# A change to a kernel

A Trainium2 kernel in Tile. Each change is traced through the code before it is run; then its result is given, and at the end why.

## The inputs

From the reference program:

~~~python
D_MODEL = 2048
BATCH = 1
SEQ = 256
DEPTH = 1
PLE_DIM = 256
D_FF = 5632
RET_HEADS = 8
RET_DK = 128
RET_DV = 256
RET_CHUNK = 128
RET_THETA = 10000.0
ATT_HEADS = 16
ATT_KV_HEADS = 4
ATT_DH = 64
WINDOW = 128
ATT_BLOCK = 128
ROPE_THETA = 500000.0
ROPE_DIMS = ATT_DH // 4
LN_EPS = 1e-5
GN_EPS = 1e-5
RET_QK = RET_HEADS * RET_DK
RET_V = RET_HEADS * RET_DV
ATT_Q = ATT_HEADS * ATT_DH
ATT_KV = ATT_KV_HEADS * ATT_DH
IN_SIZES = (RET_QK, RET_QK, RET_V, RET_V, ATT_Q, ATT_KV, ATT_KV, D_MODEL, D_MODEL)
D_IN = sum(IN_SIZES)
SPLIT_POINTS = tuple(int(v) for v in np.cumsum(IN_SIZES)[:-1])
kernel_name = "hybrid_retention_swa_sink_macaron_deepnorm"
_drawn_inputs = setup_inputs
def setup_inputs(seed: int = 0) -> dict:
    key = jax.random.key(seed)
    ks = jax.random.split(key, 20)
    f32 = jnp.float32
    beta = (8.0 * DEPTH) ** -0.25
    def nrm(k, shape, scale):
        return jax.random.normal(k, shape, f32) * scale
    x = jax.random.normal(ks[0], (BATCH, SEQ, D_MODEL), f32)
    p = jax.random.normal(ks[1], (DEPTH, BATCH, SEQ, PLE_DIM), f32)
    offset = jax.random.randint(ks[2], (BATCH, 1), 0, 4096, dtype=jnp.int32)
    positions = offset + jnp.arange(SEQ, dtype=jnp.int32)[None, :]
    ln_g = 1.0 + nrm(ks[3], (DEPTH, 4, D_MODEL), 0.02)
    ln_b = nrm(ks[4], (DEPTH, 4, D_MODEL), 0.02)
    w_ffn1_gu = nrm(ks[5], (DEPTH, D_MODEL, 2 * D_FF), D_MODEL ** -0.5)
    w_ffn1_down = nrm(ks[6], (DEPTH, D_FF, D_MODEL), beta * D_FF ** -0.5)
    w_in = nrm(ks[7], (DEPTH, D_MODEL, D_IN), D_MODEL ** -0.5)
    ret_gn_g = 1.0 + nrm(ks[8], (DEPTH, RET_V), 0.02)
    att_sinks = nrm(ks[9], (DEPTH, ATT_HEADS), 1.0)
    w_ret_out = nrm(ks[10], (DEPTH, RET_V, D_MODEL), RET_V ** -0.5)
    w_att_out = nrm(ks[11], (DEPTH, ATT_Q, D_MODEL), ATT_Q ** -0.5)
    w_mix_out = nrm(ks[12], (DEPTH, D_MODEL, D_MODEL), beta * D_MODEL ** -0.5)
    w_ffn2_gu = nrm(ks[13], (DEPTH, D_MODEL, 2 * D_FF), D_MODEL ** -0.5)
    w_ffn2_down = nrm(ks[14], (DEPTH, D_FF, D_MODEL), beta * D_FF ** -0.5)
    w_ple_gate = nrm(ks[15], (DEPTH, D_MODEL, D_MODEL), D_MODEL ** -0.5)
    w_ple_proj = nrm(ks[16], (DEPTH, PLE_DIM, D_MODEL), beta * PLE_DIM ** -0.5)
    return {"x": x, "p": p, "positions": positions, "ln_g": ln_g, "ln_b": ln_b,
            "w_ffn1_gu": w_ffn1_gu, "w_ffn1_down": w_ffn1_down, "w_in": w_in,
            "ret_gn_g": ret_gn_g, "att_sinks": att_sinks, "w_ret_out": w_ret_out,
            "w_att_out": w_att_out, "w_mix_out": w_mix_out, "w_ffn2_gu": w_ffn2_gu,
            "w_ffn2_down": w_ffn2_down, "w_ple_gate": w_ple_gate, "w_ple_proj": w_ple_proj}
def setup_inputs(seed=0):
    import zlib
    import numpy as np
    out = dict(_drawn_inputs(seed))
    spreads = {}
    factors = {}
    for name, (base, spread) in spreads.items():
        noise = np.random.default_rng([zlib.crc32(name.encode()), seed]).standard_normal(out[name].shape)
        drawn = base * np.exp(spread * noise) if base else spread * noise
        out[name] = __import__('jax').numpy.asarray(drawn.astype(out[name].dtype))
    for name, factor in factors.items():
        out[name] = (out[name] * factor).astype(out[name].dtype)
    return out
~~~

## The kernel

This version passes the check below. Parts that the changes do not touch are left out, as marked.

~~~python
from contextlib import ExitStack
import concourse.bass as bass
import concourse.tile as tile
from concourse import mybir
from concourse._compat import with_exitstack
from concourse.masks import make_identity
F32 = mybir.dt.float32
F32R = mybir.dt.float32r
I32 = mybir.dt.int32
U16 = mybir.dt.uint16
AF = mybir.ActivationFunctionType
ALU = mybir.AluOpType
PSUM = bass.MemoryType.PSUM
P = 128
S = 256
# ... lines 16 to 21 left out
LN_EPS = 1e-5
GN_EPS = 1e-5
KD = D // P
KF = FF // P
HELD_MIX = 4
FRONT = 6
WARM = 19
BUSY = 12, 2
FRONT_PAIRS = 3
HELD_PAIRS = 2, 3
# ... lines 32 to 36 left out
SEVEN_DOWN = (6, 7, 8, 9)
# ... lines 38 to 42 left out
def layer(ctx: ExitStack, tc: tile.TileContext, io):
    nc = tc.nc
    sync, act, dve, pool, pe = nc.sync, nc.scalar, nc.vector, nc.gpsimd, nc.tensor
    const = ctx.enter_context(tc.tile_pool(name="const", bufs=1))
    big = ctx.enter_context(tc.tile_pool(name="big", bufs=1))
    slots = ctx.enter_context(tc.tile_pool(name="slots", bufs=SLOTS))
    small = ctx.enter_context(tc.tile_pool(name="small", bufs=3))
    dram = ctx.enter_context(tc.tile_pool(name="dram", bufs=1, space=bass.MemoryType.DRAM))
    psum = ctx.enter_context(tc.tile_pool(name="psum", bufs=8, space=PSUM))
    def bank(name):
        return psum.tile([P, 512], F32, tag="ps", name=name)
    def banks(name):
        return [bank(name + str(j)) for j in range(2)]
    def slot(shape, dt, name):
        return slots.tile(shape, dt, tag="slot", name=name)
# ... lines 58 to 61 left out
        name, at = key[0], key[1:]
# ... lines 63 to 75 left out
        def __init__(self, key, pieces=1, queue=None):
# ... lines 77 to 188 left out
        for j, (key, _) in enumerate(items):
# ... lines 190 to 217 left out
    def fill(must=False):
        while True:
# ... lines 220 to 225 left out
            first = loaded[0] if loaded else plan[0] if plan else None
# ... lines 227 to 250 left out
    def take(key):
        if not ready:
            fill(True)
        u = ready.pop(0)
        assert u.key == key, (u.key, key)
        return u
    def done(u):
        room["used"] -= u.keeps
        fill()
    def slots_for_weights(n, ahead=45, far=90):
        room.update(slots=n, ahead=ahead, far=far)
# ... lines 262 to 266 left out
    def run_side(n=1):
        for _ in range(n):
            if side:
                side.pop(0)()
        if lazy and next(lazy[0], "end") == "end":
            lazy.pop(0)
# ... lines 273 to 302 left out
    def features_out(groups, n_k, rhs, before=None):
# ... lines 304 to 308 left out
    class Sum:
        def __init__(self, ap, n):
            self.ap, self.n, self.left = ap, n, n
        def add(self, left, right):
            (ah, al), (bh, bl) = left, right
            o = self.ap
            if len(bh.shape) == 3:
                o = o.rearrange("p (g n) -> p g n", g=2)
            first = self.left == self.n
            self.left -= 1
            pe.matmul(o, al, bh, start=first, stop=False)
            pe.matmul(o, ah, bh, start=False, stop=False)
            pe.matmul(o, ah, bl, start=False, stop=self.left == 0)
    def half_of(a, t):
        return tuple(x[:, t * P : (t + 1) * P] for x in a)
    def tokens_chunk(chunk, k0, lhs, sums, ts, kks=(0, 1)):
        for kk in kks:
            for t in ts:
                sums[t].add(half_of(lhs(k0 + kk), t), chunk.columns(kk))
    def tokens_out(key, n_k, lhs, ps, n=512, before=None):
        nk = 1024 // n
        sums = [Sum(ps[t][:, :n], n_k) for t in range(2)]
        for c in range(n_k // nk):
            if before is not None:
                before(c)
            u = take(key + (c,))
            tokens_chunk(u.chunk, c * nk, lhs, sums, (0, 1), range(nk))
            done(u)
            run_side()
    def block_units(units, keys):
        for kind, p in units:
            if kind in "PT":
                plan.extend((Transferred if kind == "T" and n else Single)(keys(n, p)) for n in range(2))
            else:
                plan.append((Seven if kind == "S" else Prepared)(keys(0, p), keys(1, p)))
    def block(name, units, keys, lhs, forms, sums, fold, before=None, extra=None):
# ... lines 345 to 347 left out
        for j, (kind, p) in enumerate(units):
# ... lines 349 to 362 left out
            steps = [
# ... lines 364 to 366 left out
            if p == sevens[-1]:
                steps = [steps[j] for j in (0, 3, 5, 4, 1, 2, 6)]
# ... lines 369 to 379 left out
        raw = slot([P, 8, P], F32, "sums")
# ... lines 381 to 394 left out
    def forms_of(parts, name):
        hi, lo = (slot([P, 8, P], F32R, name + w) for w in "hl")
        return seven_forms(whole(parts, name + "w"), hi, lo)
    def units_of(order, sevens, ahead=()):
        sevens, ahead = list(sevens), list(ahead)
        plain = [p for p in range(KD // 2) if p not in sevens + ahead]
        of = {"S": sevens, "D": ahead, "P": plain, "T": plain}
        return [(kind, of[kind].pop(0)) for kind in order]
    def block_sums(ps, units, n_k):
        s = sum(kind == "S" for kind, p in units)
        return [[Sum(ps[t][n], n_k - (2 * s if t and n else s)) for n in range(2)] for t in range(2)]
    def seven_common(p1, p6, p7, q5):
        e, w = slot([P, 2, 512], F32, "eve"), slot([P, 2, 512], F32, "evw")
        act.copy(e[:, 0], p1)
        dve.tensor_tensor(w[:, 0], e[:, 0], p6, ALU.add)
        dve.tensor_tensor(e[:, 1], w[:, 0], p7, ALU.add)
        dve.tensor_tensor(w[:, 0], q5, w[:, 0], ALU.subtract)
        dve.tensor_tensor(w[:, 1], q5, e[:, 1], ALU.subtract)
# ... lines 413 to 417 left out
    def plan_tokens(key, n_k, nk=2):
        for c in range(n_k // nk):
            plan.append(Single(key + (c,)))
    def paired_out(key, n_k, lhs, ps, before=None):
        sums = [Sum(ps[t], n_k) for t in range(2)]
        for c in range(n_k // 2):
            if before is not None and c % 2 == 0:
                before(c // 2)
            u = take(key + (c,))
            tokens_chunk(u.chunk, 2 * c, lhs, sums, (0, 1))
            done(u)
            run_side()
    def held_out(steps, lhs, sums, of_columns, first_done, between, calm=2):
        kept = []
        for j, (key, k0, n) in enumerate(steps):
            u = take(key)
            kept.append(u)
            tokens_chunk(u.chunk, k0, lhs, [sums[t][n] for t in range(2)], (0,))
            if calm:
                room["ahead"] -= u.time
                room["far"] -= u.time
                quiet(j >= len(steps) - calm)
            fill()
            run_side()
            of_columns(0, j)
        first_done()
        for j, (key, k0, n) in enumerate(steps):
            for kk in range(2):
                tokens_chunk(kept[j].chunk, k0, lhs, [sums[t][n] for t in range(2)], (1,), (kk,))
                between(2 * j + kk + 1)
            done(kept[j])
            of_columns(1, j)
    def rsqrt(dst, var, n, eps):
        v = small.tile([P, 2, n], F32, tag=f"nv{n}", name="nv")
# ... lines 452 to 455 left out
        s = small.tile([P, n], I32, tag=f"ns{n}", name="ns", bufs=2)
        dve.tensor_scalar(s, v[:, 0].bitcast(I32), 1, None, ALU.logical_shift_right)
        y = small.tile([P, n], I32, tag=f"ny{n}", name="ny", bufs=2)
        dve.tensor_scalar(y, s, -1.0, float(0x5F3759DF - 2**31), ALU.mult, ALU.add)
        def square(cur, w, name):
            b = small.tile([P, n], F32, tag=f"nb{n}", name=name)
# ... lines 462 to 469 left out
        q = small.tile([P, n], F32, tag=f"nq{n}", name="nq")
        dve.scalar_tensor_tensor(q, h, 10.0 / 3.0, h, ALU.subtract, ALU.mult)
        y1 = small.tile([P, n], F32, tag=f"nc{n}", name="ncur")
        dve.scalar_tensor_tensor(y1, q, 5.0, y0, ALU.add, ALU.mult)
        b = square(y1, v[:, 1], "nb")
        dve.scalar_tensor_tensor(dst, b, 3.0, y1, ALU.subtract, ALU.mult)
    def ln_vectors(i):
        out = []
        for name in ("ln_g", "ln_b"):
            for hf in range(2):
                v = slot([P, 1024], F32, f"{name}{i}_{hf}")
                sync.dma_start(
                    v, io[name][0, i : i + 1, hf * 1024 : (hf + 1) * 1024].broadcast_to([P, 1024])
                )
                out.append(v)
        return out[:2], out[2:]
    def ln_stats(stats, i, t, eps):
        mv = small.tile([P, 2], F32, tag="mv", name=f"mv{i}{t}")
        dve.bn_aggr(mv, stats.rearrange("p a b -> p (a b)"))
        rstd = small.tile([P, 1], F32, tag="rstd", name=f"rstd{i}{t}")
        rsqrt(rstd, mv[:, 1:2], 1, eps)
        return mv, rstd
    def ln_stats_by_root(stats, i, t, eps, between):
        mv = small.tile([P, 2], F32, tag="mv", name=f"mv{i}{t}")
        dve.bn_aggr(mv, stats.rearrange("p a b -> p (a b)"))
        root = small.tile([P, 1], F32, tag="nq1", name="nroot")
        act.activation(root, mv[:, 1:2], AF.Sqrt, bias=roots[eps], scale=4.0)
        v = small.tile([P, 1], F32, tag="nb1", name="nv")
        dve.tensor_scalar(v, mv[:, 1:2], eps, -4.0, ALU.add, ALU.mult)
        between(mv)
        cur = small.tile([P, 1], F32, tag="nc1", name="ncur")
        dve.reciprocal(cur, root)
        b = small.tile([P, 1], F32, tag="nh1", name="nb")
        dve.tensor_scalar(b, cur, cur, v, ALU.mult, ALU.mult)
        rstd = small.tile([P, 1], F32, tag="rstd", name=f"rstd{i}{t}")
# ... lines 505 to 508 left out
    def ln_center(y, t, mv, g, k0, nk):
        x = y[k0 // 4][:, t, k0 % 4 * P : (k0 % 4 + nk) * P]
        at = slice(k0 % 8 * P, (k0 % 8 + nk) * P)
        dve.scalar_tensor_tensor(x, x, mv[:, 0:1], g[k0 // 8][:, at], ALU.subtract, ALU.mult)
    def ln_scale(y, t, rstd, b, k0, nk):
        x = y[k0 // 4][:, t, k0 % 4 * P : (k0 % 4 + nk) * P]
        at = slice(k0 % 8 * P, (k0 % 8 + nk) * P)
# ... lines 516 to 519 left out
    def ln_turn(y, t, i, new, k0, nk, keep=None):
        ps = bank(f"lnps{i}{t}{k0}").rearrange("p (a b) -> p a b", a=4)[:, :nk]
        for j in range(nk):
            k = k0 + j
            pe.transpose(ps[:, j, :], y[k // 4][:, t, k % 4 * P : (k % 4 + 1) * P], ident)
        if keep is not None:
            full = keep[:, k0 % 4 : k0 % 4 + nk, t * P : (t + 1) * P]
            act.copy(full, ps)
            ps = full
        dst = new[:, k0 : k0 + nk, :]
        split(dst[:, :, t * P : (t + 1) * P], dst[:, :, S + t * P : S + (t + 1) * P], ps)
    class Norm:
# ... lines 532 to 555 left out
        def more(self, t, c):
            ln_normal(self.y, t, *self.mvr[t], *self.vectors, 4 * c, 4)
        def turn(self, t, c):
            args = self.y, t, self.i, self.new
            if c < 3 and (t, c + 1) != self.put_off:
                self.more(t, c + 1)
# ... lines 562 to 567 left out
        def follow(self, n, events):
            while events and events[0][0] == n:
                what = events.pop(0)[1]
                if what == "sums":
                    self.normal(1)
                elif what == "make":
                    make_next()
                elif what == "more":
# ... lines 576 to 581 stand in the diff
        def run(self, steps, lhs, events, blks=(), calm=2):
            self.vectors = vectors.pop()
            table_of(AF.Sqrt)
            self.new = big.tile([P, KD, 512], F32R, tag="ht", name=f"ht{self.i}")
            per = len(steps) // len(self.cols)
            self.turned, events = [], list(events)
            def of_columns(t, j):
                if (j + 1) % per == 0 and (t or j + 1 < len(steps)):
                    if t:
                        self.behind.append(j // per)
                    else:
                        self.columns(t, j // per)
            held_out(steps, lhs, self.sums, of_columns, lambda: self.normal(0), lambda n: self.follow(n, events), calm)
# ... lines 595 to 600 stand in the diff
                    sync.dma_start(self.away[c], self.y[c])
        def first(self, steps, lhs, sums, events):
            kept, events = [], list(events)
            for j, (key, k0, n) in enumerate(steps):
                u = take(key)
                kept.append(u)
                tokens_chunk(u.chunk, k0, lhs, [sums[t][n] for t in range(2)], (0,))
                fill()
                self.follow(j + 1, events)
            for j, (key, k0, n) in enumerate(steps):
# ... lines 611 to 617 stand in the diff
        for t in range(2):
            dve.bn_stats(stats[:, t, col, :], y[col][:, t])
    def load_columns(src, col, name):
        v = slot([P, 2, 512], F32, f"{name}{col}")
        sync.dma_start(v, src[col])
        return v
    pp = {}
    p_raws, p_parts, vectors = [], [], []
    def load_for_norm(i):
        vectors.append(ln_vectors(i))
# ... lines 628 to 635 left out
    def put_by(blks, between):
        pt = p_parts.pop()
        lhs = lambda k: (pt[:, k, :S], pt[:, k, S:])
        done_blks = []
        for j, blk in enumerate(blks):
            u = take(("w_pp", blk, 0))
            ps = banks(f"pp{blk}")
            sums = [Sum(b, 2) for b in ps]
            for t in range(2):
                tokens_chunk(u.chunk, 0, lhs, sums, (t,))
                if t:
                    done(u)
                between(2 * j + t + 1)
            done_blks.append((blk, ps))
        for blk, ps in done_blks:
            v = slot([P, 2, 512], F32, f"pps{blk}")
            for t in range(2):
                act.copy(v[:, t], ps[t])
            pp[blk] = dram.tile([P, 2, 512], F32, name=f"ppd{blk}")
            sync.dma_start(pp[blk], v)
    ident = const.tile([P, P], F32, name="ident")
    make_identity(nc, ident)
# ... lines 658 to 666 left out
    ht = big.tile([P, KD, 512], F32R, tag="ht", name="xt")
# ... lines 668 to 676 left out
    def rotary_table(nm):
# ... lines 678 to 689 left out
        dve.tensor_scalar(n, n, MAGIC, None, ALU.subtract)
        dve.tensor_scalar(na, n, 1.0 / 2048.0, MAGIC, ALU.mult, ALU.add)
        dve.tensor_scalar(na, na, MAGIC, 2048.0, ALU.subtract, ALU.mult)
        dve.tensor_tensor(nb, n, na, ALU.subtract)
# ... lines 694 to 711 left out
    def gu_units(name, j):
        if j == 0:
            return [("P", p) for p in range(KD // 2)]
        if name == "f2" and j in AHEAD:
            if j > 4:
                return units_of("PSDSSDSP", SEVEN, AHEAD[j])
            return units_of(*(("PPSDSDSP", SEVEN[:3]) if j % 2 else ("PPSSDSSP", SEVEN)), AHEAD[j])
        return units_of("PTSSTSST" if j >= LATE[name] else "PTSSPSST", SEVEN)
    def gu_keys(name, j):
        return lambda n, p: (name + "_gu", j, n, p)
    def down_units(n_held):
        first = [("P", p) for p in range(2 * SEVEN_DOWN[0])]
# ... lines 724 to 729 left out
        while sevens or plain:
            for kind, of in (("S", sevens), ("P", plain)):
                if of:
                    first.append((kind, of.pop(0)))
# ... lines 734 to 739 left out
        return first, second + [("P", p) for p in rest[:-n_held]], rest[-n_held:]
    def down_keys(name, b):
        return lambda n, p: (name + "_down", 2 * b + n, p)
    def plan_ffn(name):
        for j in range(KF // 4):
            block_units(gu_units(name, j), gu_keys(name, j))
        first, second, held = down_units(HELD_PAIRS[name == "f2"])
        block_units(first, down_keys(name, 0))
        block_units(second, down_keys(name, 1))
        plan.extend(Single(down_keys(name, 1)(n, p)) for n in range(2) for p in held)
    def along(n, job):
        while len(side) <= n:
            side.append(idle)
        at = side[n]
        side[n] = job if at is idle else lambda: (at(), job())
    def words_of(x, name):
        n = x.shape[1]
        parts = slot([P, 2, n], U16, name + "w")
        words = x.bitcast(U16).rearrange("p (n w) -> p w n", w=2)
        for w in range(2):
            act.copy(parts[:, w], words[:, w])
        return parts
    def turn_words(parts, name):
        n = 2 * parts.shape[2] // P
        turns = slot([P, n, P], U16, name + "t")
        sync.dma_start_transpose(turns, parts.rearrange("p w n -> p (w n)"))
        return turns
    def join_words(raw, turns):
        words = raw.bitcast(U16).rearrange("p k (t n w) -> p w k t n", t=2, w=2)
        turns = turns.rearrange("p (w t k) n -> p w k t n", w=2, t=2)
        for w in range(2):
            act.copy(words[:, w], turns[:, w])
    def ffn(name, i, ht, norm, keep, residual, keepers, away):
        if i == 0:
            slots_for_weights(9)
        rhs = lambda k: (ht[:, k, :S], ht[:, k, S:])
        raws = []
        made = {}
        def forms(p):
            return made[p // 2](p % 2)
        def turned(j, v):
            parts = words_of(v.rearrange("p t n -> p (t n)"), f"{name}{j}")
            later(3, lambda: turn(j, parts))
        def turn(j, parts):
            turns = turn_words(parts, f"{name}{j}")
            later(4, lambda: join(j, turns))
        def join(j, turns):
            raw = slot([P, 4, S], F32, f"{name}a{j}")
            raws.append(raw)
            join_words(raw, turns)
        acts = {}
        def convert(g):
            hi, lo = (slot([P, 4, S], F32R, f"{name}a{w}{g}") for w in "hl")
            act.copy(hi, raws[g])
            along(0, lambda: dve.tensor_tensor(lo, raws[g], hi, ALU.subtract))
            acts[g] = hi, lo
        for j in range(KF // 4):
            extra = seven_banks(f"{name}{j}") if j and j % 2 == 0 else None
            pg, pu = banks(f"{name}g{j}"), banks(f"{name}u{j}")
            units = gu_units(name, j)
            n_of = {(0, 0): KD, (0, 1): KD, (1, 0): KD, (1, 1): KD}
            for kind, p in units:
                if kind not in "PT":
                    for at in ((0, 0), (0, 1), (1, 0)):
                        n_of[at] -= 1
                    n_of[1, 1] -= 2
            sums = [[Sum((pg, pu)[n][t], n_of[t, n]) for n in range(2)] for t in range(2)]
            got = []
            if norm is not None and j == 0:
# ... lines 809 to 815 stand in the diff
                u += offset
                if j == 0 and norm is None and u % 2 == 0:
                    first_chunk(u // 2)
                    if u == 6:
                        slots_for_weights(24)
                    if u == 2:
                        load_constants()
                if j == 0 and u == 7:
                    for g in sorted({p // 2 for p in SEVEN}):
                        hi, lo = (slot([P, 8, P], F32R, f"{name}f{w}{g}") for w in "hl")
                        made[g] = seven_forms(keep[g], hi, lo)
                    if name == "f2":
                        g = AHEAD[1][0] // 2
                        made[g] = forms_of([ht[:, 4 * g : 4 * g + 4, :]], f"{name}f{g}")
                if name == "f2" and j in AHEAD and u == 0:
                    slots_for_weights(AHEAD_SLOTS - j)
                if j == KF // 4 - 1 and u in (4, 6):
                    convert(u // 2 - 2)
            block(f"{name}{j}", units, gu_keys(name, j), rhs, forms, sums, lambda *a: got.extend(seven_common(*a)), before, extra)
            if got:
                g, v = got
                for x, ps in ((g, pg), (v, pu)):
# ... lines 838 to 840 left out
                later(1, lambda g=g, v=v: dve.tensor_tensor(v, g, v, ALU.mult))
            else:
                v = slot([P, 2, 512], F32, f"{name}v{j}")
                for t in range(2):
                    act.activation(v[:, t], pg[t], AF.Silu)
                for t in range(2):
                    dve.tensor_tensor(v[:, t], v[:, t], pu[t], ALU.mult)
            later(3, lambda j=j, v=v: turned(j, v))
        stats = small.tile([P, 2, 4, 6], F32, tag="stats", name=name + "st", bufs=1)
        def others(n, ahead=45):
            slots_for_weights(SLOTS - 4 - n - (2 if lazy else 0), ahead, max(90, ahead + 12))
        lhs = lambda k: tuple(a[:, k % 4, :] for a in acts[k // 4])
        y = {}
        space = big.tile([P, 2 * len(SEVEN_DOWN), 8, P], F32R, tag="ht", name=name + "forms")
        made = {}
        first, second, held = down_units(HELD_PAIRS[name == "f2"])
        n_of = {}
        for b, units in enumerate((first, second + [("P", p) for p in held])):
# ... lines 859 to 866 left out
        def before_unit(u):
# ... lines 868 to 871 left out
            if u % 2 == 0:
                if 2 <= u < 2 + 2 * len(SEVEN_DOWN):
                    at = u // 2 - 1
                    made[SEVEN_DOWN[at]] = seven_forms(raws[SEVEN_DOWN[at]], space[:, 2 * at], space[:, 2 * at + 1])
                if g < KF // 4:
                    convert(g)
            if u in (11, 12):
                y[u - 11] = load_columns(residual, u - 11, name + "y")
        pn = [banks(f"{name}d{n}") for n in range(2)]
        sums = [[Sum(pn[n][t], n_of[0][t, n]) for n in range(2)] for t in range(2)]
        block(f"{name}d0", first, down_keys(name, 0), lhs, forms, sums, fold(0), before_unit)
# ... lines 883 to 889 left out
        for at, (kind, p) in enumerate(second + [("P", p) for p in held]):
            last[p // 2] = at
        def before_unit(u):
            others(2 * sum(at >= u for at in last.values()) + (4 if u < 12 else 9), 45 if u < len(second) - 5 else last_ahead)
            if u in (11, 12):
                y[u - 9] = load_columns(residual, u - 9, name + "y")
# ... lines 896 to 900 left out
        pt_ = [banks(f"{name}e{t}") for t in range(2)]
        sums = [[Sum(pt_[t][n], n_of[1][t, n]) for n in range(2)] for t in range(2)]
        block(f"{name}d1", second, down_keys(name, 1), lhs, forms, sums, fold(1), before_unit)
        slots_for_weights(27, last_ahead, last_ahead + 24)
        steps = [(down_keys(name, 1)(n, p), 2 * p, n) for n in range(2) for p in held]
        def combine(sl, p):
            dve.tensor_tensor(sl, sl, p, ALU.add)
        norm = Norm((2, 3), sums, combine, y, stats, i, 4 * LN_EPS, keepers, away, (0, 3))
        if i < 2:
            events = ((8, (0, 0)), (10, (0, 1)), (11, (0, 2)), (12, "make"), (12, "make"), (12, "sums"))
            norm.run(steps, lhs, events, (0, 1), 4)
        else:
            norm.run(steps, lhs, ((9, (0, 0)), (11, (0, 1))))
        return norm
    def joined(ps, name, dst=None):
        lo = half(name + "lo")
        v = half(name + "v") if dst is None else dst
        for f in range(2):
            act.copy(lo[:, f], ps[f][:, S:])
# ... lines 920 to 922 left out
        q = joined(ps, name)
        qs = half(name + "sh")
        dve.stream_shuffle(qs, q, shuffle)
        c, s = (v[:, None, :].broadcast_to([P, 2, S]) for v in (cos, sin))
        dve.tensor_tensor(q, q, c, ALU.mult)
        dve.tensor_tensor(qs, qs, s, ALU.mult)
        dve.tensor_tensor(dst, q, qs, ALU.add)
    SH_R = [(i + 16) % 32 for i in range(32)]
# ... lines 931 to 943 stand in the diff
        for grp in range(8, 16, 2):
            plan_tokens(("w_in_f2", grp), KD)
        plan_tokens(("w_av",), KD, nk=4)
        for grp in (20, 16, 17, 18, 19):
            plan_features([("w_in_f", grp)], KD)
        for grp in range(21, 29, 2):
            plan_tokens(("w_in_f2", grp), KD)
        for b in range(2):
            block_units(GATE_UNITS, gate_keys(b))
        for j in range(0, 8, 2):
            plan_tokens(("w_att2", j), KD // 2)
        for b in range(2):
            block_units(RET_UNITS, ret_keys(b))
        for blk in range(4):
            plan_tokens(("w_mix", blk), KD)
    def later(n, job):
        for j in range(n):
            if len(side) <= j:
                side.append(idle)
        side.insert(n, job)
    def mixers(ht, norm, residual, keepers, away):
        cos_r, sin_r = trig["r"]
        rhs = lambda k: (ht[:, k, :S], ht[:, k, S:])
        both_halves = lambda k: ht[:, k, :]
# ... lines 968 to 972 left out
        made = {}
        forms = lambda p: made[p // 2](p % 2)
        def mixer_block(name, units, keys, lhs):
            ps = [banks(name + w) for w in "ab"]
            got = []
            block(name, units, keys, lhs, forms, block_sums(ps, units, KD), lambda *a: got.extend(seven_common(*a)))
            for n in range(2):
                for t in range(2):
                    dve.tensor_tensor(got[n][:, t], got[n][:, t], ps[t][n], ALU.add)
            return got
        def values(blk, ps):
            hi, lo = (slot([P, 2, 512], F32R, f"rv{w}{blk}") for w in "hl")
            if isinstance(ps, list):
                for t in range(2):
                    split(hi[:, t], lo[:, t], ps[t])
# ... lines 988 to 1012 stand in the diff
        made.clear()
        slots_for_weights(14)
        lazy.append(rotary_table("a"))
        lazy.append(sums_ahead(ahead[0:2], 2, 2))
        for j in range(4):
            bank(f"pass{j}")
        rq[:] = [slot([P, 4, S], F32, f"rq{j}") for j in range(2)]
        rk[:] = [slot([P, 4, S], F32, f"rk{j}") for j in range(2)]
        for grp in range(8):
            ps = banks(f"rqk{grp}")
# ... lines 1023 to 1049 left out
        def ret2(h):
            def f():
# ... lines 1052 to 1062 left out
                st = small.tile([P, 2, 6], F32, tag="gst", name=f"gst{h}")
                mv = small.tile([P, 2, 2], F32, tag="gmv", name=f"gmv{h}")
# ... lines 1065 to 1069 left out
        def ret2b(h):
            def f():
                ps, mv = keep.pop(("m", h))
                rs = small.tile([P, 2], F32, tag="grs", name=f"grs{h}")
                rsqrt(rs, mv[:, :, 1], 2, GN_EPS)
                o = half(f"ron{h}")
                for t in range(2):
                    dve.tensor_scalar(
                        o[:, t], ps[:, t, :DV], mv[:, t, 0:1], rs[:, t : t + 1], ALU.subtract, ALU.mult
# ... lines 1079 to 1086 left out
        def ret3(h):
            def f():
                parts = slot([P, 2, 1024], U16, f"rw{h}")
                for e in range(2):
                    o = keep.pop(("o", h + e)).rearrange("p t n -> p (t n)").bitcast(U16)
                    words = o.rearrange("p (n w) -> p w n", w=2)
                    for w in range(2):
                        act.copy(parts[:, w, 512 * e : 512 * e + 512], words[:, w])
                along(3, lambda: ret3b(h, parts))
            return f
        def ret3b(h, parts):
            turns = turn_words(parts, f"r{h}").rearrange("p (w h t e) n -> p h w e t n", w=2, h=2, t=2)
            raw = slot([P, 2, 2, S], F32, f"rraw{h}")
            def join(e):
                words = raw[:, e].bitcast(U16).rearrange("p e (t n w) -> p w e t n", t=2, w=2)
                for w in range(2):
                    act.copy(words[:, w], turns[:, e, w])
            along(4, lambda: join(0))
            along(5, lambda: (join(1), ret3c(h, raw[:, 0])))
            along(6, lambda: ret3c(h + 1, raw[:, 1]))
        def ret3c(h, x):
            ret_t[h] = slot([P, 2, 512], F32R, f"rett{h}")
            for e in range(2):
# ... lines 1110 to 1112 left out
                dve.scalar_tensor_tensor(lo, x[:, e], gk, hi, ALU.mult, ALU.subtract)
        both = lambda a, b: lambda: (a(), b())
        def two_heads(h, at=0):
            steps = (
# ... lines 1117 to 1119 left out
            for j, step in enumerate(steps):
                along(at + j, step)
        two_heads(0)
        lazy.append(sums_ahead(ahead[2:5], 2, 3))
        for h in range(0, HR, 2):
            ps = banks(f"rg{h}")
# ... lines 1126 to 1132 left out
            along(0, ret2c(h))
            along(1, ret2c(h + 1))
            along(2, ret3(h))
# ... lines 1136 to 1139 left out
        ps = banks("av")
        tokens_out(("w_av",), KD, rhs, ps, n=256)
        for t in range(2):
            dve.tensor_copy(akv[:, 2 + t, :], ps[t][:, :S])
        def attention_features(grp):
            j = grp - 16
            ps = banks(f"aqk{j}")
# ... lines 1147 to 1151 left out
        assert not side
        att_t = []
        def att1(m):
            def f():
                c = m // 4
                q, k = aq[c][:, m % 4, :], akv[:, c, :]
                ps = banks(f"as{m}")
# ... lines 1159 to 1163 left out
                mx = small.tile([P, 2, 2], F32, tag="amx", name=f"amx{m}")
# ... lines 1165 to 1171 left out
                nm = small.tile([P, 2, 2], F32, tag="anm", name=f"anm{m}")
                dve.tensor_scalar(nm, mx, -1.0, None, ALU.mult)
                es = small.tile([P, 2, 2], F32, tag="aes", name=f"aes{m}")
                dve.tensor_tensor(es, skb, mx, ALU.subtract)
                keep["a", m] = s, nm, es
            return f
        def att1b(m):
            def f():
                s, nm, es = keep["a", m]
                act.activation(es, es, AF.Exp)
                sm = small.tile([P, 2, 2], F32, tag="asm", name=f"asm{m}")
# ... lines 1183 to 1210 left out
        def att2c(m):
            def f():
                turns = keep.pop(("t", m)).rearrange("p (w k) n -> p w (k n)", w=2)
# ... lines 1214 to 1219 left out
        def att3(m):
            def f():
# ... lines 1222 to 1233 left out
                for e in range(2):
                    r = slice(e * DH, (e + 1) * DH)
                    act.copy(d[r, :S], ps[e][r, :S])
                    dve.tensor_tensor(d[r, S:], ps[e][r, :S], d[r, :S], ALU.subtract)
            return f
        at = [[] for _ in range(40)]
        for m in range(8):
            for j, part in ((0, att1), (1, att1b), (2, att1c), (4, att2), (6, att2b), (9, att2c), (11, att3)):
                at[4 * m + j].append(part(m))
# ... lines 1243 to 1245 left out
        slots_for_weights(14)
        lazy.append(sums_ahead(ahead[5:7], 0, 2))
        sig = []
        for j in range(4):
            if j == 3:
                slots_for_weights(18)
            def before(c, j=j):
                if c == 0 and j >= 2:
                    g = j - 2
                    made[g] = forms_of([ht[:, 4 * g : 4 * g + 4, :]], f"gaf{g}")
            ps = banks(f"gt{j}")
            paired_out(("w_in_f2", 21 + 2 * j), KD, rhs, ps, before)
            sig.append(slot([P, 2, 512], F32, f"sig{j}"))
            for t in range(2):
                act.copy(sig[-1][:, t], ps[t])
        assert not side
        slots_for_weights(22)
# ... lines 1263 to 1269 left out
        def turned(v, kk):
# ... lines 1271 to 1273 left out
            for j in range(2):
                for t in range(2):
                    pe.transpose(ps[:, j, t * P : (t + 1) * P], v[:, t, (kk + j) * P : (kk + j + 1) * P], ident)
            split(mt[:, :, :S], mt[:, :, S:], ps)
        def by_words(n):
            parts = words_of(sig[n].rearrange("p t n -> p (t n)"), f"mx{n}")
            along(3, lambda: by_turns(n, parts))
        def by_turns(n, parts):
            turns = turn_words(parts, f"mx{n}")
            raw = slot([P, 4, S], F32, f"mxraw{n}")
            along(4, lambda: join_words(raw, turns))
            along(5, lambda: [mixed(raw[:, e : e + 2]) for e in (0, 2)])
# ... lines 1286 to 1289 left out
        slots_for_weights(14)
        lazy.append(sums_ahead(ahead[7:8], 0, 2))
        for j in range(4):
            v = sig[4 + j]
            act.activation(v, v, AF.Sigmoid)
            pa = banks(f"ma{j}")
# ... lines 1296 to 1298 left out
            if j == 1:
                made[0] = forms_of(ret_t[:2], "mrf")
                slots_for_weights(20)
        for b in range(2):
# ... lines 1303 to 1309 left out
            if b == 0:
                for n in range(2):
                    along(1 + n, lambda n=n: by_words(n))
                continue
            side.append(idle)
            side.extend(lambda v=v, kk=kk: turned(v, kk) for v in sig[2 * b : 2 * b + 2] for kk in (0, 2))
        stats = small.tile([P, 2, 4, 6], F32, tag="stats", name="mixst", bufs=1)
        def combine(sl, p):
            dve.scalar_tensor_tensor(sl, sl, ALPHA, p, ALU.mult, ALU.add)
        lhs = lambda k: of_pairs(mix_t, k)
        slots_for_weights(16)
        lazy.append(sums_ahead(ahead[8:], 3, 2))
        for blk in range(3):
            if blk == 2:
                load_for_norm(1)
            ps = banks(f"mo{blk}")
            y[blk] = load_columns(residual, blk, "mixy")
            tokens_out(("w_mix", blk), KD, lhs, ps)
# ... lines 1328 to 1330 left out
        y[3] = load_columns(residual, 3, "mixy")
        ps = banks("mo3")
        sums = [[Sum(ps[t], KD)] for t in range(2)]
        make_for_norm()
        first = KD // 2 - HELD_MIX
        slots_for_weights(26, 112, 160)
        for c in range(first):
            u = take(("w_mix", 3, c))
            tokens_chunk(u.chunk, 2 * c, lhs, [sums[t][0] for t in range(2)], (0, 1))
            done(u)
            run_side()
        steps = [(("w_mix", 3, c), 2 * c, 0) for c in range(first, KD // 2)]
        norm = Norm((3,), sums, combine, y, stats, 1, LN_EPS, keepers, away, (0, 2))
        norm.run(steps, lhs, ((8, (0, 0)), (10, (0, 1)), (10, "sums"), (11, "make"), (12, "make")), (2, 3), 4)
        return norm
    def embedding(ht, norm, y):
        stats = small.tile([P, 2, 4, 6], F32, tag="stats", name="plst", bufs=1)
        def finish(blk, ps, sg, t, pieces=1):
            sl = y[blk][:, t]
            n = 512 // pieces
            for at in (slice(j * n, j * n + n) for j in range(pieces)):
                act.activation(sg[:, t, at], ps[:, at], AF.Sigmoid)
            for at in (slice(j * n, j * n + n) for j in range(pieces)):
                dve.tensor_tensor(sg[:, t, at], sg[:, t, at], pp[blk][:, t, at], ALU.mult)
            dve.scalar_tensor_tensor(sl, sl, ALPHA, sg[:, t], ALU.mult, ALU.add)
            dve.bn_stats(stats[:, t, blk, :], sl)
# ... lines 1357 to 1361 left out
        def rows_of_vectors():
            for c0, n in ((0, 1024), (1024, 512)):
                raw = slot([P, n], F32, f"lnraw{c0}")
                pool.memset(raw[:96], 0.0)
                for j, name in enumerate(("ln_b", "ln_g")):
# ... lines 1367 to 1369 left out
                act.copy(v[:96], raw[:96])
                dve.tensor_tensor(v[32:64], raw[32:64], v[32:64], ALU.subtract)
                for c in range(n // 512):
                    vectors_by_row[(c0 + 512 * c) // 512] = v[:66, 512 * c : 512 * c + 512]
        def scale(blk):
            sl = y[blk][:, 1]
            dve.tensor_tensor(sl, sl, g[blk // 2][:, blk % 2 * 512 : blk % 2 * 512 + 512], ALU.mult)
            v = slot([P, 2, 512], F32R, f"yg{blk}")
            split(v[:, 0], v[:, 1], sl)
            scaled[blk] = v
        def last_half():
            ps = {blk: bank(f"pln{blk}") for blk in range(3)}
            for blk in range(3):
                for e in range(2):
                    pe.matmul(ps[blk], ident_r, scaled[blk][:, e], start=e == 0, stop=False)
            spare = bank("plw")
            def busy(n):
                for _ in range(n):
                    pe.matmul(spare, ident_r, scaled[0][:, 0], start=True, stop=True)
            busy(BUSY[0])
            finish(3, pgs[1], sg, 1, 2)
            mv, rstd = ln_stats_by_root(stats[:, 1], 3, 1, LN_EPS, lambda mv: None)
            sm = two_rows.rearrange("p (a b) -> p a b", b=32)
# ... lines 1393 to 1398 left out
            pe.transpose(pt[:96, :P], two_rows, ident)
            busy(BUSY[1])
            st = small.tile([96, P], F32R, tag="plnst", bufs=1, name="plnst")
            act.copy(st, pt[:96, :P])
            last, at = y[3][:, 1], slice(512, 1024)
            out = io["out"][0, P : 2 * P]
            dve.scalar_tensor_tensor(last, last, mv[:, 0:1], g[1][:, at], ALU.subtract, ALU.mult)
            dve.tensor_tensor(st[64:96], pt[64:96, :P], st[64:96], ALU.subtract)
# ... lines 1407 to 1409 left out
                piece = last[:, c : c + 256]
                dve.scalar_tensor_tensor(piece, piece, rstd, b[1][:, 512 + c : 768 + c], ALU.mult, ALU.add)
                sync.dma_start(out[:, 1536 + c : 1792 + c], piece)
            for blk in range(3):
                sl = y[blk][:, 1]
                if blk != 1:
                    act.mul(sl, ps[blk], rstd)
                else:
# ... lines 1418 to 1462 stand in the diff
                first_half(*ln_stats(stats[:, 0], 3, 0, LN_EPS))
            steps = [(key + (c,), 2 * c, 0) for c in range(KD // 2)]
            held_out(steps, lhs, [[s] for s in sums], lambda t, j: None, first_done, lambda n: None, 0)
            last_half()
    def first_chunk(c):
        if c == 0:
            load_x_chunk(0)
            fill()
# ... lines 1471 to 1473 left out
    def load_x_chunk(c):
        raw = slot([P, 4, S], F32, f"xraw{c}")
# ... lines 1476 to 1480 left out
        parts = [slice(0, 1), slice(1, 2), slice(2, 4)]
        for at in parts:
            sync.dma_start(raw[:, at], io["xT"][c][:, at])
        for queue in (act, sync):
            u = plan.pop(0)
            u.load(pieces=2, queue=queue)
            u.chunk.make_hi()
            room["used"] += u.keeps
            ready.append(u)
        first, second = (u.chunk for u in ready)
        split_x(c, parts[0])
        first.make_part(first.parts[0])
        split_x(c, parts[1])
        first.make_part(first.parts[1])
        for at in second.parts:
            second.make_part(at)
        split_x(c, parts[2])
    def split_x(c, at):
        to = ht[:, 4 * c : 4 * c + 4, :][:, at]
        split(to[:, :, :S], to[:, :, S:], x_parts[c][:, at])
    def warm_up():
        ps = bank("warm")
        for _ in range(WARM):
            pe.transpose(ps[:, :P], ident, ident)
    with tc.manual_schedule():
        dve.memset(warm, 0.0)
        for eps, v in roots.items():
            dve.memset(v, 4.0 * eps)
        act.activation(warm, warm, AF.Silu)
        plan_ffn("f1")
        plan.extend(Single(("w_pp", blk, 0)) for blk in range(2))
# ... lines 1512 to 1518 stand in the diff
        norm = ffn("f1", 0, ht, None, x_parts, x_columns, (), rows[0])
        norm = mixers(norm.new, norm, rows[0], kept, rows[1])
        norm = ffn("f2", 2, norm.new, norm, norm.keep, rows[1], (), None)
        embedding(norm.new, norm, norm.y)
        assert not (plan or loaded or ready or side or lazy) and not room["used"]
def kernel(**inputs):
    import numpy as np
    import concourse.bacc as bacc
# ... lines 1527 to 1571 left out
    arrays = {
# ... lines 1573 to 1589 left out
        "w_rv": by_tokens(rv),
# ... lines 1591 to 1594 left out
        "w_pg": by_tokens(a["w_ple_gate"][0]),
# ... lines 1596 to 1608 left out
~~~

## The check

Each version is built for the chip and then run in the instruction-level simulator with its race detector on. The run must end, and the outputs must be finite and agree with the reference within bounds. A version can fail by a data race, a semaphore race, a deadlock, NaN or inf, wrong values, a read of memory that it has not written, or a refusal by the build. The simulator fills memory that was never written with NaN and refuses most reads of bytes that still belong to an earlier tile. Tile gives a tile its slot at its first write; tiles of one tag take their slots in the order in which the code first writes them, while other ready work may be reordered; a deadlock over slots is found when the kernel is built.

## Change 1, to the kernel above

~~~diff
--- before.py
+++ after.py
@@ -576,6 +576,8 @@
                     self.more(*self.put_off)
                 elif what == "go":
                     quiet(False)
+                elif what == "part":
+                    self.part()
                 else:
                     self.turned.append(what)
                     self.turn(*what)
@@ -595,6 +597,17 @@
             if blks:
                 put_by(blks, lambda n: self.follow(2 * len(steps) + n, events))
             assert not events
+        def part(self):
+            parts = words_of(self.y[3].rearrange("p t n -> p (t n)"), f"ln{self.i}")
+            along(0, lambda: self.go_over(parts))
+        def go_over(self, parts):
+            turns = turn_words(parts, f"ln{self.i}")
+            along(3, lambda: self.join(turns))
+        def join(self, turns):
+            raw = slot([P, 4, S], F32, f"lnraw{self.i}")
+            join_words(raw, turns)
+            act.copy(self.new[:, 12:, :S], raw)
+            along(1, lambda: dve.tensor_tensor(self.new[:, 12:, S:], raw, self.new[:, 12:, :S], ALU.subtract))
         def put_away(self):
             if self.away is not None:
                 for c in range(4):
@@ -611,7 +624,7 @@
                 tokens_chunk(kept[j].chunk, k0, lhs, [sums[t][n] for t in range(2)], (1,))
                 done(kept[j])
                 self.follow(len(steps) + j + 1, events)
-            assert not events and len(set(self.turned)) == 8
+            assert not events and len(set(self.turned)) == 6
             self.put_away()
             table_of(AF.Silu if self.i < 2 else AF.Sigmoid)
     def block_stats(stats, y, col):
@@ -809,7 +822,7 @@
                 front, units = units[:FRONT_PAIRS], units[FRONT_PAIRS:]
                 steps = [(gu_keys(name, 0)(n, p), 2 * p, n) for _, p in front for n in range(2)]
                 norm.first(steps, rhs, sums, (
-                    (3, (1, 0)), (5, "more"), (5, (1, 1)), (7, (0, 2)), (8, (1, 2)), (9, (0, 3)), (10, (1, 3)), (10, "go"),
+                    (3, (1, 0)), (5, "more"), (5, (1, 1)), (7, (0, 2)), (8, (1, 2)), (9, "part"), (10, "go"),
                 ))
                 slots_for_weights(24)
             def before(u, j=j, offset=KD // 2 - len(units)):
@@ -931,13 +944,13 @@
     SH_A = [i + 8 if i < 8 else i - 8 if i < 16 else i for i in range(32)]
     GATE_UNITS = units_of("PPSSPSSP", (0, 1, 2, 3))
     RET_UNITS = units_of("PPPSPSPP", (0, 1))
-    VALUE_UNITS = units_of("PSPSSPSP", (0, 1, 2, 3))
+    VALUE_UNITS = units_of("PPSSPSSP", (0, 1, 2, 3))
     gate_keys = lambda b: lambda n, p: ("w_in_f2", 29 + 4 * b + 2 * n, p)
     value_keys = lambda n, p: ("w_rv", 1 + n, p)
+    outer_keys = lambda n, p: ("w_rv", 3 * n, p)
     ret_keys = lambda b: lambda n, p: ("w_ret2", 4 * b + 2 * n, p)
     def plan_mixers():
-        plan_tokens(("w_rv", 0), KD)
-        plan_tokens(("w_rv", 3), KD)
+        block_units([("P", p) for p in range(KD // 2)], outer_keys)
         block_units(VALUE_UNITS, value_keys)
         for grp in range(8):
             plan_features([("w_in_f", grp)], KD)
@@ -988,25 +1001,24 @@
             else:
                 split(hi, lo, ps)
             rv[blk] = hi, lo
-        ps = banks("rv0")
-        sums = [[Sum(ps[t], KD)] for t in range(2)]
-        norm.first([(("w_rv", 0, c), 2 * c, 0) for c in range(FRONT)], rhs, sums, (
-            (5, (1, 0)), (6, (1, 1)), (8, (1, 2)), (8, "more"), (9, (1, 3)), (10, (0, 3)), (10, "go"),
+        ps = [banks("rv0"), banks("rv3")]
+        sums = [[Sum(ps[n][t], KD) for n in range(2)] for t in range(2)]
+        norm.first([(outer_keys(n, p), 2 * p, n) for p in range(FRONT_PAIRS) for n in range(2)], rhs, sums, (
+            (5, (1, 0)), (6, (1, 1)), (8, (1, 2)), (8, "more"), (9, "part"), (10, "go"),
         ))
         slots_for_weights(24)
-        for c in range(FRONT, KD // 2):
-            u = take(("w_rv", 0, c))
-            tokens_chunk(u.chunk, 2 * c, rhs, [sums[t][0] for t in range(2)], (0, 1))
-            done(u)
-        values(0, ps)
+        for p in range(FRONT_PAIRS, KD // 2):
+            if p in (4, 6):
+                g = p // 2 - 2
+                made[g] = forms_of([ht[:, 4 * g : 4 * g + 4, :]], f"rvf{g}")
+            for n in range(2):
+                u = take(outer_keys(n, p))
+                tokens_chunk(u.chunk, 2 * p, rhs, [sums[t][n] for t in range(2)], (0, 1))
+                done(u)
+                run_side()
+        for n in range(2):
+            values(3 * n, ps[n])
         ahead = [(gu_keys("f2", j)(0, p), gu_keys("f2", j)(1, p)) for j in AHEAD for p in AHEAD[j]]
-        ps = banks("rv3")
-        def before(c):
-            if c in (2, 4):
-                g = c // 2 - 1
-                made[g] = forms_of([ht[:, 4 * g : 4 * g + 4, :]], f"rvf{g}")
-        tokens_out(("w_rv", 3), KD, rhs, ps, before=before)
-        values(3, ps)
         slots_for_weights(22)
         for n, v in enumerate(mixer_block("rvs", VALUE_UNITS, value_keys, rhs)):
             values(1 + n, v)
@@ -1418,45 +1430,47 @@
                     dve.tensor_scalar(sl, ps[blk], rstd, None, ALU.mult)
                 sync.dma_start(out[:, blk * 512 : blk * 512 + 512], sl)
         lhs = lambda k: (ht[:, k, :S], ht[:, k, S:])
-        for blk in range(4):
+        for j in range(4):
+            pp[j] = load_columns(pp, j, "ppr")
+        pair = [banks(f"pg{blk}") for blk in range(2)]
+        sums = [[Sum(pair[n][t], KD) for n in range(2)] for t in range(2)]
+        steps = [(("w_pg", n, p), 2 * p, n) for p in range(FRONT_PAIRS) for n in range(2)]
+        norm.first(steps, lhs, sums, (
+            (1, (0, 2)), (1, "sums"), (5, (1, 0)), (6, (1, 1)), (7, (1, 2)), (7, "more"), (8, "part"), (10, "go"),
+        ))
+        slots_for_weights(24)
+        for p in range(FRONT_PAIRS, KD // 2):
+            for n in range(2):
+                u = take(("w_pg", n, p))
+                tokens_chunk(u.chunk, 2 * p, lhs, [sums[t][n] for t in range(2)], (0, 1))
+                done(u)
+                run_side()
+        sgs = [slot([P, 2, 512], F32, f"sg{blk}") for blk in range(2)]
+        for at, (blk, t) in enumerate(((0, 0), (1, 0), (0, 1), (1, 1))):
+            along(at, lambda blk=blk, t=t: finish(blk, pair[blk][t], sgs[blk], t))
+        run_side()
+        g, b = ln_vectors(3)
+        two_rows = small.tile([P, 96], F32, tag="plnm", bufs=1, name="plnm")
+        pool.memset(two_rows, 0.0)
+        ident_r = small.tile([P, P], F32R, tag="identr", bufs=1, name="identr")
+        act.copy(ident_r, ident)
+        along(4, rows_of_vectors)
+        along(5, lambda: scale(0))
+        along(7, lambda: scale(1))
+        for blk in range(2, 4):
             pgs = banks(f"pg{blk}")
             sums = [Sum(b, KD) for b in pgs]
             sg = slot([P, 2, 512], F32, f"sg{blk}")
             key = ("w_pg", blk)
-            if blk == 0:
-                for j in range(4):
-                    pp[j] = load_columns(pp, j, "ppr")
-                steps = [(key + (c,), 2 * c, 0) for c in range(FRONT)]
-                norm.first(steps, lhs, [[s] for s in sums], (
-                    (1, (0, 2)), (1, "sums"), (5, (1, 0)), (6, (1, 1)), (7, (1, 2)), (7, "more"), (8, (1, 3)),
-                    (9, (0, 3)), (10, "go"),
-                ))
-                slots_for_weights(24)
-                for c in range(FRONT, KD // 2):
-                    u = take(key + (c,))
-                    tokens_chunk(u.chunk, 2 * c, lhs, sums, (0, 1))
-                    done(u)
-            elif blk < 3:
+            if blk < 3:
                 for c in range(KD // 2):
                     u = take(key + (c,))
                     tokens_chunk(u.chunk, 2 * c, lhs, sums, (0, 1))
                     done(u)
                     run_side()
-            if blk < 3:
                 finish(blk, pgs[0], sg, 0)
                 later(1, lambda blk=blk, pgs=pgs, sg=sg: finish(blk, pgs[1], sg, 1))
-                if blk == 0:
-                    g, b = ln_vectors(3)
-                    two_rows = small.tile([P, 96], F32, tag="plnm", bufs=1, name="plnm")
-                    pool.memset(two_rows, 0.0)
-                    ident_r = small.tile([P, P], F32R, tag="identr", bufs=1, name="identr")
-                    act.copy(ident_r, ident)
-                if blk == 1:
-                    later(3, rows_of_vectors)
-                    later(4, lambda: scale(0))
-                    later(6, lambda: scale(1))
-                if blk == 2:
-                    later(6, lambda: scale(2))
+                later(6, lambda: scale(2))
                 continue
             def first_done():
                 finish(3, pgs[0], sg, 0)
@@ -1512,7 +1526,8 @@
         plan_mixers()
         plan.extend(Single(("w_pp", blk, 0)) for blk in range(2, 4))
         plan_ffn("f2")
-        for blk in range(4):
+        block_units([("P", p) for p in range(KD // 2)], lambda n, p: ("w_pg", n, p))
+        for blk in range(2, 4):
             plan_tokens(("w_pg", blk), KD)
         kept = sorted({p // 2 for p in SEVEN})
         warm_up()
~~~

### Trace

1. Hunks in order.
 - `follow` gains the event "part".
 - `Norm` gains `part`, `go_over` and `join`. These use slots for words, turns and raw; a sync DMA transpose; and writes to `self.new[:, 12:, :S]` and `self.new[:, 12:, S:]`.
 - The assert on `self.turned` goes from 8 to 6.
 - In `ffn`, the events (0,3) and (1,3) are replaced by "part" at 9.
 - `VALUE_UNITS` is reordered, `outer_keys` is new, and the plan for `w_rv` 0 and 3 becomes pairs.
 - In `mixers`, rv0 and rv3 are summed together in four banks, with `run_side` per unit.
 - In `embedding`, pg0 and pg1 are summed together likewise; `finish`, `rows_of_vectors` and `scale` are queued by `along`.
 - The plan for `w_pg` 0 and 1 becomes pairs.

2. Does each norm still turn six distinct pieces?
 - Mixers: `norm.run` turned (0,0), (0,1), (0,2), and `first` turns (1,0), (1,1), (1,2). That is six.
 - f2: (0,0), (0,1) in run, then (1,0), (1,1), (0,2), (1,2). Six.
 - Embedding: (0,0), (0,1), then (0,2), (1,0), (1,1), (1,2). Six.
 - The assert holds on all three.

3. Is `self.y[3]` normalised for both token halves before `words_of` reads it?
 - `turn` runs `self.more(t, c + 1)` when `c < 3` and the piece is not put off. Piece (1,2) therefore brings (1,3) everywhere.
 - The f1 norm puts off (0,3), and "more" at 8 comes before "part" at 9.
 - The mixer norm puts off (0,2), done by "more" at 5; then turn (0,2) at 7 makes (0,3).
 - The embedding norm puts off (0,3), with "more" at 7 and "part" at 8.
 - In every case column 3 is complete and its writer is traced first.

4. Are shapes and engines legal?
 - `y[3]` is [128, 2, 512] fp32, flattened to 1024; `parts` is [128, 2, 1024] U16.
 - `turns` has n = 2·1024/128 = 16, so it is [128, 16, 128] U16, issued from sync. The Trainium skill's DMA page asks for HWDGE, a 2-byte dtype and an SBUF destination; all three hold.
 - `raw` is [128, 4, 256]. `self.new[:, 12:, :S]` is [128, 4, 256] fp32r, an ACT copy in SBUF. The low part is a VectorE subtract over three SBUF tensors that all start at partition 0. Shapes agree.

5. When are the high and low parts written, in the order in which the code issues instructions? `run_side` does `side.pop(0)()`, so index 0 inside a job means the next call. `part` does `along(0, go_over)` at event 9. Nothing printed in `first` calls `run_side`: its second loop has `tokens_chunk`, `done` and `follow`. The count in mixers starts at `for p in range(FRONT_PAIRS, KD // 2)`, that is p = 3..7, with one call after each (p, n).
 - Call 1, after (3,0): `go_over` issues the transpose and does `along(3, join)`. side = [idle, idle, idle, join].
 - Call 2, after (3,1): idle. Call 3, after (4,0): no job of `part`. Call 4, after (4,1): idle.
 - Call 5, after (5,0): `join` issues `act.copy(self.new[:, 12:, :S], raw)` and `along(1, lo)`. side = [idle, lo].
 - Call 6, after (5,1): idle.
 - Call 7, after (6,0): the subtract into `self.new[:, 12:, S:]`.
 Jobs left in `side` earlier do not shift this: `along` uses absolute indices and joins its job to whatever stands there.

6. Which unit first reads rows 12 and 13?
 - At (6,0), `tokens_chunk(u.chunk, 2 * p, rhs, ...)` has k0 = 12, and `rhs(12)` is `(ht[:, 12, :S], ht[:, 12, S:])`.
 - `Sum.add` unpacks the left side as (ah, al) and issues first `pe.matmul(o, al, bh, ...)`, so `ht[:, 12, 256:384]` is read as the stationary operand.
 - This stands before call 7 in the code. The high part, from call 5, is in time. The low part is not.

7. Could anything else have written the low half?
 - `ln_turn` with `split` writes both halves of rows k0..k0+nk, for the turned pieces only; c = 3 is no longer turned in any norm, so rows 12..15 have `join` and its follow-up as sole writers.
 - `self.new` is a fresh tile of tag "ht" in `big` with bufs=1. Its bytes belonged before to the `space` tile of the FFN: 8·8·128·4 = 32768 bytes per partition, equal to 16·512·4 for `ht`.
 - The read therefore falls on bytes that no instruction of the new tile has written.

8. Could dependency tracking put the subtract ahead of the matmul? Dependencies follow the traced order: a write traced after a read becomes one that must wait for that read, not its producer. The body also stands in `tc.manual_schedule()`. Nothing holds the matmul back for a later-traced writer.

9. Might an unseen line call `run_side` more often? The body of `fill` and the lines after `slots_for_weights` are left out. In the printed code `held_out` calls `fill()` and then `run_side()`, and `tokens_out` calls `done(u)` and then `run_side()`, so the two are kept apart. No printed line supplies a seventh call before (6,0).

10. Embedding has the same loop, p = 3..7 with a call after each n. "part" at 8 also precedes the loop, and the low part comes again at call 7, after (6,0) has read row 12. In f2, the calls stand in omitted lines of `block`, so that count cannot be formed.

11. Other places.
 - PSUM: four banks for rv0 and rv3 plus turning banks fit in eight.
 - `made[0]` and `made[1]` are built at p = 4 and 6 from rows 0..7, all turned before, and precede `mixer_block`.
 - `outer_keys(1, p)` is ("w_rv", 3, p), and plan and take alternate n in the same order.
 - `pp[j]` is reloaded before `finish` reads it.
 - `scale(0)` at 5 comes after `finish(0, t=1)` at 2.
 - Whether a kept group includes column 3 depends on `SEVEN`, which is left out.

12. Weighing: the read of the low half of row 12 in the mixers precedes its only write in issue order, on every schedule, and is met before the repeat in the embedding. The expected end is a refused read of bytes that still belong to an earlier tile. NaN or wrong numbers would follow only if that read were let through.

Verdict before the run: it reads memory that it has not written, or goes out of bounds (chance of passing: 6 in 100).

### Result

The version read memory that it had not written, or went out of bounds.

~~~text
RuntimeError: Attempt to read data for sbuf tensor ht0_5937 (id: 1201) accessed memory that's potentially conflicting with
  - f1forms_4095 (line 867, id: 823)
~~~

## Trying a fix

Steps 5 to 7 hold: `ht0_5937` (id 1201) is the mixers' `self.new`, and `f1forms_4095` (line 867, id 823) is the FFN's `space`, whose bytes the unwritten low half still covers. The subtract in `join` must precede (6,0); issuing it there serves all three norms.

~~~diff
--- before.py
+++ after.py
@@ -608,5 +608,5 @@
             join_words(raw, turns)
             act.copy(self.new[:, 12:, :S], raw)
-            along(1, lambda: dve.tensor_tensor(self.new[:, 12:, S:], raw, self.new[:, 12:, :S], ALU.subtract))
+            dve.tensor_tensor(self.new[:, 12:, S:], raw, self.new[:, 12:, :S], ALU.subtract)
         def put_away(self):
             if self.away is not None:
~~~

Both halves of rows 12 to 15 are now issued at call 5, one call before the last that precedes (6,0), in mixers and embedding alike. The order of slots hardly moves and `raw` has its last reader sooner. The f2 norm rests on calls in left-out lines of `block`, likely one per P unit and n, which would fit. A second fault in the regrouped banks or in a kept group with column 3 could still be hidden. Chance of passing: 76 in 100.

The patched version passed the check.

The run confirms that with the subtract issued in `join` itself, at call 5, every read of rows 12 to 15 finds written bytes, in the f2 norm too, for which the try guessed at left-out lines of `block`. The tensor in the message is named by `name=f"ht{self.i}"`: `ht0` is the `self.new` that the f1 norm makes and that `mixers` reads as `ht`, not the tile made by the norm at the end of `mixers`. The patch cures the fault. It gives up one thing: the subtract no longer stands two calls after the high copy, so VectorE's queue may wait there for ScalarE. The patched version was not run on a chip.

## Why change 1 failed

The deciding rule is that Tile derives dependencies from traced order, so a write traced after a read cannot feed it. That is how Tile works and no printed line shows it. Before the change, `ln_turn` wrote both halves of column 3 through `split`, within `first`, ahead of the loop. A chip would be harmed too (not run): by the code the matmul is ahead of its producer and would multiply stale FFN data.

The trace in hindsight. Steps 5 to 7 decided it, and they hold: the subtract comes at call 7 and only six calls precede (6,0). The result settles step 9's doubt, since no left-out line supplied enough earlier calls. It bears out the end expected in step 12, a refused read of an earlier tile's bytes. Step 10's f2 count still cannot be formed from printed lines, but the patched version passed with that norm in it. The embedding repeat in step 10 goes through the same `join`, so the one edit mends it as well. Step 11's question about kept groups rests on the left-out value of `SEVEN`; the pass shows no fault from it.

To carry over. When a producer is deferred through a job queue that advances once per unit, count the calls up to its last write, the low half included, and compare with the first unit that reads those rows.
